# A change to a kernel

A Trainium2 kernel in raw Bass. Each change is traced through the code before it is run; then its result is given, and at the end why.

## The inputs

From the reference program:

~~~python
D_MODEL = 1024
BATCH = 1
SEQ = 256
DEPTH = 1
MEM_LEN = 256
POOL_WINDOWS = (2, 4, 8, 16)
POOL_GROUPS = 4
POOL_GROUP_DIM = D_MODEL // 8
POOL_DIM = POOL_GROUPS * POOL_GROUP_DIM
MLA_HEADS = 8
QK_NOPE_DIM = 128
QK_ROPE_DIM = 64
V_HEAD_DIM = 128
Q_LORA_RANK = 384
KV_LORA_RANK = 256
MLA_V_DIM = MLA_HEADS * V_HEAD_DIM
ROPE_THETA = 10000.0
Q_BLOCK = 128
XATTN_HEADS = 4
XATTN_HEAD_DIM = 128
XATTN_DIM = XATTN_HEADS * XATTN_HEAD_DIM
N_BRANCHES = 3
IN_SPLIT_SIZES = (POOL_DIM, Q_LORA_RANK, KV_LORA_RANK, QK_ROPE_DIM, XATTN_DIM, N_BRANCHES * D_MODEL)
D_IN = sum(IN_SPLIT_SIZES)
N_GROUPS = 4
EXPERTS_PER_GROUP = 8
N_EXPERTS = N_GROUPS * EXPERTS_PER_GROUP
TOP_K = 2
D_EXPERT = D_MODEL // 4
MOE_BLOCK = 128
RMS_EPS = 1e-6
NEG_INF = -1e30
N_HEADS = 16
HEAD_DIM = D_MODEL // N_HEADS
N_MIXERS = 2
CHUNK = 64
LEFT_CHUNKS = 8
BAND = (LEFT_CHUNKS + 1) * CHUNK
REL_CLIP = 128
N_REL = (CHUNK - 1) + REL_CLIP + 1
N_A_LAYERS = (DEPTH + N_MIXERS - 1) // N_MIXERS
def setup_inputs(seed=0):
    out = dict(first_inputs(seed))
    for name, value in second_inputs(seed + 1).items():
        if name != "x":
            out[name + "_2"] = value
    return out
def setup_inputs(seed=0):
    import zlib
    import numpy as np
    out = dict(_drawn_inputs(seed))
    spreads = {}
    factors = {'gate_b': 3.337,
     'mem_norm_g': 2.777,
     'b_router_group': 8.0,
     'b_router_expert': 2.71,
     'g_post_mix_2': 3.501,
     'g_pre_ffn_2': 3.595,
     'g_post_ffn_2': 4.84}
    for name, (base, spread) in spreads.items():
        noise = np.random.default_rng([zlib.crc32(name.encode()), seed]).standard_normal(out[name].shape)
        drawn = base * np.exp(spread * noise) if base else spread * noise
        out[name] = __import__('jax').numpy.asarray(drawn.astype(out[name].dtype))
    for name, factor in factors.items():
        out[name] = (out[name] * factor).astype(out[name].dtype)
    return out
~~~

## The kernel

This version passes the check below. Parts that the changes do not touch are left out, as marked.

~~~python
from contextlib import ExitStack
import numpy as np
import concourse.bass as bass
from concourse import mybir
F = mybir.dt.float32
FR = mybir.dt.float32r
B = mybir.dt.bfloat16
TAKEN_OFF = 1000.0
I32 = mybir.dt.int32
ALU = mybir.AluOpType
ACT = mybir.ActivationFunctionType
AX = mybir.AxisListType.X
# ... lines 13 to 63 left out
        self.semaphore, self.sems, self.value, self.real = semaphore, {}, {}, False
# ... lines 65 to 67 left out
    def up(self, name, *key):
        if name not in self.sems:
            self.sems[name] = self.semaphore("p_" + name.replace(" ", "_"))
        n = self.count[name] = self.count.get(name, 0) + 1
        assert self.real or (name, key) not in self.value, (name, key)
        self.value[name, key] = n
        self.latest = (self.sems[name], n)
        return self.sems[name], 1
    def at(self, name, *key):
        return (self.sems[name], self.value[name, key]) if self.real else (None, 1)
    def own(self):
        return self.latest
# ... lines 80 to 86 left out
class Piece:
    def __init__(self, unit, first, rows, k0, last):
        self.unit, self.first, self.rows, self.k0, self.last = unit, first, rows, k0, last
# ... lines 90 to 112 left out
        self.slot, self.before, self.nth = [0] * self.dense_end, [None] * self.dense_end, []
# ... lines 114 to 265 left out
def program(nc, ctx, x, xT, mem, memT, positions, gate_b, grow, w_route, b_route, rel_ext, cst, out, wt, dense,
# ... lines 267 to 272 left out
    up, at, own = points.up, points.at, points.own
# ... lines 274 to 279 left out
    H = sb("H", [P, 2, 1024])
# ... lines 281 to 288 left out
    X = sb("X", [P, 2, 1024])
    memory = H.rearrange("p i n -> p (i n)").rearrange("p (t n) -> p t n", t=8)
# ... lines 291 to 311 left out
    def rms(name):
        k = st[:, RMS[name]:RMS[name] + 8]
        return k[:, 0:4], k[:, 4:8]
# ... lines 315 to 329 left out
    vv = H
# ... lines 331 to 377 left out
    def slot_view(u):
# ... lines 379 to 383 left out
        else:
            v = (wide_slots + [t.rearrange("p a n -> p (a n)") for t in (gb, X)])[z - RAW - EXT][:, 0:k * n]
# ... lines 386 to 420 left out
    last = {key: run[-1] for key, run in wt.run.items()}
# ... lines 422 to 426 left out
    rr = rms("pre")[1][:, 2:4]
# ... lines 428 to 445 left out
    def sync(e, real):
# ... lines 447 to 506 left out
        xs, ov = (v.rearrange("a (i p) n -> p (a i) n", p=P) for v in (x, out))
        load("ident", C[:, 0:C_TRI], cst[:, 0:C_TRI])
        fetch(0)
        for c in range(4):
            load(f"mem{c}", memory[:, 2 * c:2 * c + 2, :], memT[c].rearrange("p (t n) -> p t n", t=2))
            for u in ((1, 2), (3, 4), (5,), (6,))[c]:
                fetch(u)
        load("cst", C[:, C_TRI:C_END], cst[:, C_TRI:C_END])
        load("pos", posi[:, :], positions)
        fetch(7)
        load("xT", x_turned, xT.rearrange("p (t n) -> p t n", t=8))
        fetch(8)
        load("mem", memory_rows, mem.rearrange("p (i n) -> p i n", i=2))
        fetch(9)
        load("x", X[:, :, :], xs)
        def first_unit(*key):
            return wt.pieces[wt.run[key][0]].unit
        def expert(n):
            if n == 3:
                e.wait_ge(*at("values", "m", 3))
            if n == 6:
                e.wait_ge(*at("piece", last["br", 2, 1]))
            if n == 8:
                e.wait_ge(*at("piece", last["gate", 1, 1]))
            if n == 11:
                e.wait_ge(*at("merged", 4, 1))
                e.wait_ge(*at("biased", 5, 1))
            if n == 12:
                e.wait_ge(*at("piece", last["br", 1, 1]))
            if n == 15:
                e.wait_ge(*at("turn", "merged", 4, 1))
                fetch_early_quarter()
            if n == 17:
                e.wait_ge(*at("piece", wt.half_use))
            if n == 20:
                e.wait_ge(*at("piece", last["out", 1]))
            if n == 23:
                for z in range(2):
                    fetch_early_half(z)
                e.wait_ge(*at("h2", 1))
            u = wt.dense_end + n
            if u == wt.parted[0]:
                fetch_parted()
            elif u == wt.last_up[0]:
                fetch_last_up()
            elif u in wt.joined:
                fetch_joined(u)
            elif u not in wt.leader and u not in wt.parted + wt.last_up:
                fetch(u)
        bias_at = {first_unit(*key) + k: n for n, (key, k) in enumerate((
            (("gate", 2, 0), 0), (("gate", 2, 1), 0), (("gate", 1, 0), 0), (("gate", 1, 1), 1), (("br", 1, 0), 1),
            (("br", 1, 1), 1)))}
        expert_at = {first_unit(*key) + k: n for n, (key, k) in enumerate((
            (("uv", 0), 0), (("gate", 2, 0), 0), (("gate", 2, 0), 1), (("gate", 1, 1), 1), (("br", 1, 0), 0),
            (("br", 1, 0), 1), (("br", 1, 1), 1), (("out", 0), 0), (("out", 0), 2), (("out", 0), 3)))}
        for u in range(10, wt.dense_end):
            if u in bias_at:
                gate_bias(bias_at[u])
            fetch(u)
            if u in expert_at:
                expert(expert_at[u])
        for n in range(10, wt.expert_end - wt.dense_end):
            expert(n)
        e.wait_ge(*at("counted"))
        flag_value = e.value_load(flag[0:1, 0:1], min_val=0, max_val=256)
        if real:
            with e.If(flag_value > limit):
                general_sync(e)
        for n in range(RAW):
            if n == 5:
                e.wait_ge(*released(max(u for u in range(wt.expert_end) if wt.slot[u] == RAW + EXT + BIG)))
                load("gfin", gb[:, 1, :], grow[0:1, :].to_broadcast([P, 1024]))
                load("pm", gb[:, 0, :], grow[1:2, :].to_broadcast([P, 1024]))
            fetch(wt.expert_end + n)
        e.wait_ge(*at("block 1", 1, 1))
        load("pf", gb[:, 1, :], grow[2:3, :].to_broadcast([P, 1024]))
        load("bias", bias, rel_ext)
        for u in range(wt.expert_end + RAW, len(wt.units)):
            fetch(u)
        for i in range(2):
# ... lines 587 to 592 stand in the diff
        e.wait_ge(*at("combined", 6))
        with e.Fori(0, 32) as n:
            e.wait_ge(f_go, 1)
            e.sem_clear(f_go)
            e.dma_start(wg_, w_gate_e[0, bass.ds(n, 1)].rearrange("e (p k) n -> p (e k n)", p=P)).then_inc(f_w, 16)
            e.dma_start(wu_, w_up_e[0, bass.ds(n, 1)].rearrange("e (p k) n -> p (e k n)", p=P)).then_inc(f_w, 16)
            e.dma_start(wd_.rearrange("p (k n) -> p k n", k=2),
                        w_down_e[0, bass.ds(n, 1)].rearrange("e (k p) n -> p (e k) n", p=P)).then_inc(f_w, 16)
        e.wait_ge(f_go, 1)
    def gate_pair(n):
        return 2 if n == 5 else 1
    def tensor(e, real):
        tenant = {}
        def enter(b, *freed):
            if tenant.get(b):
                e.wait_ge(*at(*tenant[b]))
            tenant[b] = freed
        def warm(n, b, src=None):
            src = C if src is None else src
            enter(b)
            for _ in range(n):
                e.matmul(bank[b][:, 0:P], src[:, 0:P], src[:, 0:P], start=True, stop=True)
        def turn(name, src, nt, banks, ready, freed="lo", only=None):
            n = 0
            for a in range(0, nt, 4) if only is None else only:
                for i in range(2):
                    k = min(4, nt - a)
                    b = banks[n]
                    n += 1
                    enter(b, freed, name, a, i)
                    for point in ready[i]:
                        e.wait_ge(*point)
                    for j in range(k):
                        t = e.transpose(bank[b][:, P * j:P * j + P], src[:, i, P * (a + j):P * (a + j) + P], ident)
                    t.then_inc(*up("turn", name, a, i))
        def turn_tiles(name, src, table, tiles, ready):
            for k in tiles:
                enter(table[k][0], "lo", name, k)
            for i in range(2):
                e.wait_ge(*ready[i])
                for k in tiles:
                    t = e.transpose(rows_at(table[k])[:, P * i:P * i + P], src[:, i, P * k:P * k + P], ident)
            t.then_inc(*up("turn", name, tiles[0]))
        def spread(name, b):
            enter(b, name, 0)
            e.wait_ge(*at("diag", name))
            for i in range(2):
                t = e.matmul(bank[b][:, P * i:P * i + P], ones, diag[:, P * i:P * i + P], start=True, stop=True)
            t.then_inc(*up("spread", name))
        def two_term(o, pairs, first, final, check=True):
            for n, (a, w) in enumerate(pairs):
                t = e.matmul(o, a, w, start=first and n == 0, stop=final and n == 2, skip_group_check=not check)
            return t
        def tokens(key, d, y, freed, ready=(), later=(), parts=False):
            cols = wt.units[wt.pieces[wt.run[key][0]].unit][1][1]
            for q in wt.run[key]:
                p = wt.pieces[q]
                h, l = halves(q)
                (yh, yl), t0 = (y[p.k0 // 4], p.k0 // 4 * 4) if parts else (y, 0)
                for point in ready if p.k0 == 0 else later if p.k0 == 4 else ():
                    e.wait_ge(*point)
                e.wait_ge(*at("wl", q))
                if p.k0 == 0:
                    enter(2 * d, *freed, 0)
                order = [(kk, i) for kk in range(p.rows) for i in range(2)]
                for kk, i in sorted(order, key=lambda s: s[1]) if p.last else order:
                    if (p.k0 + kk, i) == (0, 1):
                        enter(2 * d + 1, *freed, 1)
                    k, sl = p.k0 + kk, slice(P * i, P * i + P)
                    a, b = yh[:, k - t0, sl], yl[:, k - t0, sl]
                    t = two_term(bank[2 * d + i][:, 0:cols], ((a, h[:, kk]), (b, h[:, kk]), (a, l[:, kk])), k == 0,
                                 k == wt.total[key] - 1)
                    if p.last and (kk, i) == (p.rows - 1, 0):
                        t.then_inc(*up("piece", q, 0))
                t.then_inc(*up("piece", q))
                yield
        def features(key, b0, y, freed, ready=(), later=(), row=None):
            yh, yl = y
            m = wt.units[wt.pieces[wt.run[key][0]].unit][1][1] // P
            for q in wt.run[key]:
# ... lines 673 to 917 left out
        def turn_x1(a, i):
            for k in range(a, a + 4):
# ... lines 920 to 923 left out
                t = e.matmul(turned(k)[:, P * i:P * i + P], X[:, i, P * k:P * k + P], ident, start=(i == 0 and k % 2 == 0),
# ... lines 925 to 945 left out
        def gather(g):
            e.wait_ge(*at("sel", g))
            for a in range(2):
                enter(2 + a, ("XE dve", "XE act")[a], g)
                for kk in range(4 * a, 4 * a + 4):
                    for i in range(2):
                        t = e.matmul(bank[2 + a][:, P * (kk % 4):P * (kk % 4) + P], H[:, i, P * kk:P * kk + P],
# ... lines 953 to 960 left out
        def gather_first(n):
            if n < 2:
                enter(2 + n, "XE act", "part", 2 + n)
            for kk in (2 * n, 2 * n + 1):
                c = 256 * (n // 2) + P * (kk % 2)
                for i in range(2):
                    t = e.matmul(bank[2 + n % 2][:, c:c + P], H[:, i, P * kk:P * kk + P], hot[:, P * i:P * i + P],
# ... lines 968 to 1147 left out
        def r_values(k):
# ... lines 1149 to 1152 left out
            for i in range(2):
                for z in range(2):
                    h, o = 2 * k + z, 64 * z
                    pt, cols = PT4[h % 4], slice(P * i, 256)
                    t = e.matmul(bank[7][o:o + 64, cols], H[:, i, 64 * h:64 * h + 64], pt[:, 256 * i:256 * i + 256 - P * i],
# ... lines 1158 to 1173 left out
        def o_tile(k, *parts):
            wide(wt.run["o", k // 2][k % 2], "gained o", (mT[0][:, k, :], mT[1][:, k, :]), k == 0, k == 7,
# ... lines 1176 to 1186 left out
        for step, _ in enumerate(pairs("r", 16, r_scores, r_values)):
# ... lines 1188 to 1196 left out
        def turn_ffn(i, *tiles):
            for k in tiles:
                b = FFN_BANK[i][k]
                enter(b, "lo", "ffn", k, i)
                if k % 4 == 0:
                    e.wait_ge(*at("added", "o", i, k // 4))
                e.transpose(bank[b][:, P * i:P * i + P], X[:, i, P * k:P * k + P], ident).then_inc(*up("turn", "ffn", k, i))
# ... lines 1204 to 1234 left out
        def down_tile(c, k, *parts):
            wide(wt.run["fd", c][k], "gained out", (ah[c % 2][:, k, :], al[c % 2][:, k, :]), c == 0 and k == 0,
# ... lines 1237 to 1254 left out
    def general_tensor(e):
# ... lines 1256 to 1266 left out
        for n, (a, i) in enumerate((a, i) for a in (0, 4) for i in range(2)):
            for j in range(4):
                t = e.transpose(bank[4 + n][:, P * j:P * j + P], H[:, i, P * (a + j):P * (a + j) + P], ident)
# ... lines 1270 to 1294 left out
    def scalar(e, real):
# ... lines 1296 to 1316 left out
        def mean(name, i):
            ss = rms(name)[0]
# ... lines 1319 to 1398 left out
        for i in range(2):
            if i:
                e.wait_ge(*own())
            square(rms("mem")[0][:, i:i + 1], memory_rows[:, i, :], junk, "mem", i)
        split_to(13)
        e.wait_ge(*have("x"))
        for i in range(2):
            e.wait_ge(*(own() if i else at("squared", "mem", 1)))
            square(rms("x")[0][:, i:i + 1], X[:, i, :], junk, "x", i)
        e.wait_ge(*at("factor", "mem", 0))
        for i in range(2):
            e.wait_ge(*at("piece", last["mkv", 1]))
            e.activation(xv[:, i, :], bank[2 + i][:, :], ACT.Copy, scale=rms("mem")[1][:, i:i + 1]).then_inc(
# ... lines 1412 to 1415 left out
        for j in range(2):
            keep(xqT[:, 2 * j:2 * j + 2, :], two(4 + j), at("piece", last["xq"]), "xq", j)
        def latents():
            yield from stream("qd")
            for i in range(2):
                e.wait_ge(*(at("piece", last["qd"], 0) if i == 0 else at("piece", last["qd"])))
                e.wait_ge(*(own() if i else at("factor", "x", 0)))
                square(rms("q")[0][:, i:i + 1], bank[2 + i][:, 0:384], square_, "q", i, scale=rms("x")[1][:, i:i + 1])
# ... lines 1424 to 1426 left out
            for i in range(2):
                e.wait_ge(*at("piece", last["kvd"]))
                e.wait_ge(*at("squared", "q", 1) if i == 0 else own())
                square(rms("kv")[0][:, i:i + 1], bank[i][:, 0:256], square_, "kv", i, scale=rms("x")[1][:, i:i + 1])
# ... lines 1431 to 1442 left out
            for i in range(2):
                e.wait_ge(*(at("piece", last["pool"]) if i else at("piece", last["pool"], 0)))
                e.activation(uu[:, i, :], bank[2 + i][:, :], ACT.Copy, scale=rms("x")[1][:, i:i + 1]).then_inc(
# ... lines 1446 to 1448 left out
            for key, dst, name in (("uqn", qnT, "qn"), ("uk", knT, "kn")):
                for a in range(2):
                    yield from stream((key, a))
                    for j in range(2):
                        keep(dst[:, 4 * a + 2 * j:4 * a + 2 * j + 2, :], two(2 * (1 - a) + j), at("piece", last[key, a]),
# ... lines 1454 to 1460 left out
            for a in range(2):
                yield from stream(("uv", a))
                for i in range(2):
                    keep(vv[:, i, 512 * a:512 * a + 512], bank[2 * (1 - a) + i][:, :], at("piece", last["uv", a]), "v", a, i)
# ... lines 1465 to 1515 left out
        for c in range(2):
            for i in range(2):
# ... lines 1518 to 1520 left out
                square(rms("h2")[0][:, 2 * c + i:2 * c + i + 1], X[:, i, 512 * c:512 * c + 512], junk[:, 0:512], "h2", c, i)
        e.wait_ge(*at("turn", "x1", 4, 1))
        e.copy(x1T[3], bank[7][:, :].rearrange("p (j n) -> p j n", j=2)).then_inc(*up("x1T act", 6))
        e.wait_ge(*at("factor", "h2", 0))
        for i in range(2):
            e.activation(H[:, i, :].rearrange("p (k c) -> p k c", k=8), X[:, i, :].rearrange("p (c k) -> p k c", k=8), ACT.Copy,
                         scale=rms("h2")[1][:, i:i + 1]).then_inc(*up("h2", i))
# ... lines 1528 to 1581 left out
        for h in range(2):
            for i in range(2):
# ... lines 1584 to 1586 left out
                square(rms("fin")[0][:, 2 * h + i:2 * h + i + 1], bank[4 + 2 * h + i][:, :], junk, "fin", h, i)
            split_to(LATE + 3 + h)
        def keep_v(c):
            for i in range(2):
                e.wait_ge(*(at("piece", last["v", c]) if i else at("piece", last["v", c], 0)))
                if (c, i) == (0, 0):
                    e.wait_ge(*at("factors"))
                e.activation(H[:, i, 512 * c:512 * c + 512], bank[2 + i][:, :], ACT.Copy, scale=rr[:, i:i + 1]).then_inc(
# ... lines 1595 to 1608 left out
        for i in range(2):
            e.wait_ge(*at("block 1", 1, i))
            e.wait_ge(*(at("squared", "fin", 1, 1) if i == 0 else at("squared", "pre", 0)))
            square(rms("pre")[0][:, i:i + 1], X[:, i, :], junk, "pre", i)
# ... lines 1613 to 1616 left out
        for step, _ in enumerate(attention("r", 16, 384, causal_exps("r"), r_finish, 6, PT4)):
# ... lines 1618 to 1626 left out
        for i in range(2):
            for c in range(2):
# ... lines 1629 to 1633 left out
                square(rms("o")[0][:, 2 * c + i:2 * c + i + 1], bank[2 * c + i][:, :], junk, "o", c, i, scale=1 / 32)
# ... lines 1635 to 1642 left out
        for i in range(2):
            e.wait_ge(*at("added", "o", i, 1))
            e.wait_ge(*(at("squared", "ffn", 0) if i else at("squared", "o", "mean", 1)))
            square(rms("ffn")[0][:, i:i + 1], X[:, i, :], junk, "ffn", i, scale=1 / 32)
            if i == 0:
                split_to(q_o + AHEAD)
        for c in range(12):
            z = c % 2
            if c < 11:
# ... lines 1652 to 1654 left out
                e.wait_ge(*at("scaled gate", c, 0))
# ... lines 1656 to 1663 left out
        for i in range(2):
            for c in range(2):
                e.wait_ge(*(at("piece", q_f) if (i, c) == (1, 1) else at("piece", q_f, i, c)))
                e.wait_ge(*(at("squared", "ffn", 1) if (i, c) == (0, 0) else own()))
                square(rms("out")[0][:, 2 * c + i:2 * c + i + 1], bank[2 * c + i][:, :], junk, "out", c, i, scale=1 / 32)
# ... lines 1669 to 1681 left out
    def vector(e, real):
# ... lines 1683 to 1752 left out
            e.tensor_reduce(mx(h), v, AX, ALU.max, negate=True).then_inc(*up("step", "top", "x", h))
            e.wait_ge(*own())
            e.tensor_tensor(mx(h), mx(h), x_scale, ALU.mult).then_inc(*up("maximum", "x", h))
        def masked(name, h, scores, masks, scale):
            for i in range(2):
                t = e.tensor_tensor_reduce(causal_parts(S[h % 3])[i], causal_parts(scores)[i], masks[i], scale, -NEG,
                                           ALU.add, ALU.min, mx(h)[:, i:i + 1])
# ... lines 1760 to 1782 left out
        e.wait_ge(*at("factor", "mem", 0))
        spread("mem row", rms("mem")[1])
# ... lines 1785 to 1793 left out
        def latents():
            yield from stream("qd")
            yield
            e.wait_ge(*at("factor", "q", 0))
            for i in range(2):
                e.tensor_scalar(lat[:, i, :], bank[2 + i][:, 0:384], rms("q")[1][:, i:i + 1], rms("x")[1][:, i:i + 1],
# ... lines 1800 to 1803 left out
            e.wait_ge(*at("factor", "kv", 0))
            e.wait_ge(*at("sines"))
            for i in range(2):
                src, tm = bank[i], L3[2][:, 128 * i:128 * i + 128]
                factor = rms("x")[1][:, i:i + 1]
                e.tensor_scalar(lat2[:, i, :], src[:, 0:256], rms("kv")[1][:, i:i + 1], factor, ALU.mult, ALU.mult)
                x1, x2, ct, sn = src[:, 256:288], src[:, 288:320], cosb[:, i, :], sinb[:, i, :]
                e.scalar_tensor_tensor(tm[:, 0:32], x1, factor, ct, ALU.mult, ALU.mult)
                e.scalar_tensor_tensor(tm[:, 32:64], x2, factor, sn, ALU.mult, ALU.mult)
                e.scalar_tensor_tensor(tm[:, 64:96], x2, factor, ct, ALU.mult, ALU.mult)
                e.scalar_tensor_tensor(tm[:, 96:128], x1, factor, sn, ALU.mult, ALU.mult).then_inc(*up("roped k", i))
                e.wait_ge(*own())
                for z in (0, 64):
                    e.tensor_tensor(kr[:, i, z:z + 32], tm[:, 0:32], tm[:, 32:64], ALU.subtract)
                    t = e.tensor_tensor(kr[:, i, z + 32:z + 64], tm[:, 64:96], tm[:, 96:128], ALU.add)
# ... lines 1819 to 1832 left out
            for i in range(2):
# ... lines 1834 to 1839 left out
                e.wait_ge(*(at("piece", last["uqr"], 0) if i == 0 else at("piece", last["uqr"])))
# ... lines 1841 to 1853 left out
                e.tensor_tensor(o[:, :, 32:64], tc, td, ALU.add).then_inc(*up("q turns", i))
# ... lines 1855 to 1874 left out
        def gate(n):
            br, c = branches[n]
            q = last["gate", br, c]
            yield from stream(("gate", br, c))
            e.wait_ge(*have(f"gate{n % 2}", n // 2 + 1))
            for i, g in enumerate(gts[n // 5]):
# ... lines 1881 to 1883 left out
                e.scalar_tensor_tensor(g, bank[2 * gate_pair(n) + i][:, :], rms("x")[1][:, i:i + 1], gbt[n % 2], ALU.mult,
                                       ALU.add).then_inc(*up("biased", n, i))
        def branch(n):
            br, c = branches[n]
            q = last["br", br, c]
            yield from stream(("br", br, c))
            for i, g in enumerate(gts[n // 5]):
                m = merged[:, i, 512 * c:512 * c + 512]
                e.wait_ge(*at("tanh", n, i))
                e.tensor_scalar(g, g, 0.5, 0.5, ALU.mult, ALU.add).then_inc(*up("step", "gate", n, i))
# ... lines 1894 to 1896 left out
                if br:
                    e.wait_ge(*own())
                    e.tensor_tensor(m, m, g, ALU.add).then_inc(*up("merged", n, i))
# ... lines 1900 to 1929 left out
        def first_residual(c, i):
            xs = X[:, i, 512 * c:512 * c + 512]
            e.wait_ge(*(at("piece", last["out", c], 0) if i == 0 else at("piece", last["out", c])))
            e.tensor_tensor(xs, xs, bank[2 * c + i][:, :], ALU.add).then_inc(*up("x1", c, i))
# ... lines 1934 to 1953 left out
        e.wait_ge(*at("factor", "h2", 0))
        for i in range(2):
            e.wait_ge(*at("logits", i))
            e.scalar_tensor_tensor(L[:, i, :], bank[i][:, 0:36], rms("h2")[1][:, i:i + 1], brow, ALU.mult, ALU.add).then_inc(
# ... lines 1958 to 1967 left out
        for i in range(2):
            t = e.scalar_tensor_tensor(EM[:, i, :].rearrange("p (g k) -> p g k", g=4),
                                       OG[:, i, :].unsqueeze(2).to_broadcast([P, 4, 8]), tm_[:, i, :],
                                       el[:, i, :].rearrange("p (g k) -> p g k", g=4), ALU.subtract, ALU.add)
# ... lines 1972 to 1994 left out
        def weigh():
            e.wait_ge(*at("route exp"))
            for i in range(2):
                t = e.tensor_tensor_reduce(W[:, i, :], E32[:, i, :], M[:, i, :], 1.0, 0.0, ALU.mult, ALU.add, sm[:, i, :])
# ... lines 1999 to 2085 left out
        for b in (6, 7):
            e.wait_ge(*own())
            e.tensor_copy(MOT[:, 512 * (b - 4):512 * (b - 4) + 512], bank[b][:, :]).then_inc(*up("MOT dve", b))
        def two_of(v):
            return v.rearrange("p (j n) -> p j n", j=2)
        def keep_q(c):
            e.wait_ge(*at("piece", last["q", c]))
            e.scalar_tensor_tensor(qT[:, 2 * c:2 * c + 2, :], bank[0][:, :].rearrange("p (j n) -> p j n", j=2), 0.125,
                                   krow.unsqueeze(1).to_broadcast([P, 2, 256]), ALU.mult, ALU.mult).then_inc(
                                       *up("kept q", c, 0))
        def keep_k(c):
            e.wait_ge(*at("piece", last["k", c]))
            e.tensor_tensor(kT[:, 2 * c:2 * c + 2, :], bank[1][:, :].rearrange("p (j n) -> p j n", j=2),
                            krow.unsqueeze(1).to_broadcast([P, 2, 256]), ALU.mult).then_inc(*up("kept k", c, 0))
        def later_projections():
            for key, c in QKV[3:9]:
                yield from stream((key, c))
                (keep_q if key == "q" else keep_k)(c)
            yield from stream(QKV[9])
        def r_soften(h):
            e.wait_ge(*at("scores", "r", h // 2))
            if h == 0:
                e.wait_ge(*at("bias masked"))
            masked("r", h, bank[4 + h % 2], (bias[:, h, 128:256], bias[:, h, :]), -1.0)
        def r_finish(h):
            if h % 2:
                k = h // 2
                e.wait_ge(*at("out hi", "r", k))
                e.tensor_tensor(mT[1][:, k, :], bank[7][:, 0:256],
                                mT[0][:, k, :].bitcast(F), ALU.subtract).then_inc(*up("finished", "r", k))
        first = stream(("q", 0))
        next(first)
        e.wait_ge(*at("piece", last["q", 0]))
        e.tensor_scalar(qT[:, 0:2, :], two_of(bank[0][:, :]), 0.125, None, ALU.mult).then_inc(*up("kept q", 0, 0))
        whole(first)
        e.wait_ge(*have("gfin"))
        e.wait_ge(*at("factor", "fin", 0))
        for i in range(2):
            for h in range(2):
                cols = slice(512 * h, 512 * h + 512)
                e.scalar_tensor_tensor(X[:, i, cols], bank[4 + 2 * h + i][:, :], rms("fin")[1][:, i:i + 1], gb[:, 1, cols],
                                       ALU.mult, ALU.mult).then_inc(*up("block 1", h, i))
        first = stream(("k", 0))
        next(first)
        e.wait_ge(*at("piece", last["k", 0]))
        e.tensor_copy(kT[:, 0:2, :], two_of(bank[1][:, :])).then_inc(*up("kept k", 0, 0))
        for i in range(2):
            e.wait_ge(*at("factor", "pre", i))
        e.tensor_tensor(rr, rms("fin")[1][:, 0:2], rms("pre")[1][:, 0:2], ALU.mult).then_inc(*up("factors"))
        e.wait_ge(*own())
        spread("krow", rr)
        whole(first)
        first = stream(("v", 0))
        next(first)
        next(first)
        spread_row("krow", 6)
        for v, name in ((qT, "kept q"), (kT, "kept k")):
            v = v[:, 0:2, :]
            e.tensor_tensor(v, v, krow.unsqueeze(1).to_broadcast([P, 2, 256]), ALU.mult).then_inc(*up(name, 0, 1))
        whole(first)
        fill = later_projections()
        next(fill)
        for step, _ in enumerate(attention("r", 16, r_soften, causal_parts, r_finish, (1,))):
            if step < 12:
                for _ in range(FILL_B[step]):
                    next(fill, None)
            if step == 11:
                whole(fill)
            if step in TILE_AT:
                k = TILE_AT[step]
                split_to(wt.run["o", k // 2][k % 2] + (AHEAD if k < 6 else AHEAD - 1))
        def low_ffn(i, tiles):
            sl = slice(P * i, P * i + P)
            for k in tiles:
                e.wait_ge(*at("hi", "ffn", k, i))
                e.scalar_tensor_tensor(hT[1][:, k, sl], bank[FFN_BANK[i][k]][:, sl], G[:, G_FFN2 + k:G_FFN2 + k + 1],
                                       hT[0][:, k, sl].bitcast(F), ALU.mult, ALU.subtract).then_inc(*up("lo", "ffn", k, i))
        def add_normed(name, row, ready):
            e.wait_ge(*ready)
            def gained(i, c):
# ... lines 2166 to 2176 stand in the diff
            added(0, 0)
            gained(1, 0)
            added(0, 1)
            gained(1, 1)
            if name == "o":
                low_ffn(0, range(4))
# ... lines 2183 to 2189 stand in the diff
        low_ffn(1, range(4, 8))
        split_to(wt.run["o", 3][1] + AHEAD)
        def summed(name, c, q, dst, banks):
            e.wait_ge(*at("piece", q))
            for j, b in enumerate(banks):
                e.tensor_reduce(dst[:, j, :], bank[b][:, :].rearrange("p (z n) -> p n z", z=2), AX, ALU.add).then_inc(
                    *up("summed " + name, c, j))
        rows = krow.unsqueeze(1).to_broadcast([P, 2, 256])
        def summed_gate(c):
            if c:
                e.wait_ge(*at("al", c - 1))
            summed("gate", c, last["fg", c], two_of(S[0]), (4, 5))
        def scaled_gate(c):
            e.wait_ge(*at("summed gate", c, 1))
            e.tensor_tensor(two_of(S[0]), two_of(S[0]), rows, ALU.mult).then_inc(*up("scaled gate", c, 0))
        for c in range(12):
            z = c % 2
            if c < 11:
                whole(stream(("fg", c)))
                summed_gate(c)
                if c:
                    scaled_gate(c)
                else:
                    e.wait_ge(*at("factor", "ffn", 1))
                    spread("ffn row", rms("ffn")[1])
                whole(stream(("fu", c)))
                if c == 0:
                    spread_row("ffn row", 2)
                    scaled_gate(c)
                summed("up", c, last["fu", c], two_of(S[1]), (6, 7))
                e.wait_ge(*own())
                e.wait_ge(*at("silu", c, 0))
                e.tensor_tensor(S[1], S[0], S[1], ALU.mult).then_inc(*up("a", c, 0))
                e.wait_ge(*at("ah", c))
                e.tensor_tensor(al[z].rearrange("p k n -> p (k n)"), S[1], ah[z].rearrange("p k n -> p (k n)").bitcast(F),
                                ALU.subtract).then_inc(*up("al", c))
            if c:
                whole(stream(("fd", c - 1)))
        add_normed("out", 1, have("pf"))
    def general_vector(e):
        e.wait_ge(*at("combined", 6))
        for b in range(4, 8):
            t = e.tensor_copy(MOT[:, 512 * (b - 4):512 * (b - 4) + 512], bank[b][:, :])
        t.then_inc(f_m, 1)
        e.wait_ge(f_t, 1)
        for h in range(2):
            for i in range(2):
                t = e.tensor_copy(MO[:, i, 512 * h:512 * h + 512], bank[4 + 2 * h + i][:, :])
        t.then_inc(f_m, 1)
        e.wait_ge(f_m, 2)
        e.tensor_copy(WC, W).then_inc(f_end, 1)
        e.wait_ge(f_end, 1)
        e.sem_clear(f_end)
        with e.Fori(0, 32):
            e.sem_inc(f_go, 1)
            e.wait_ge(f_s, 1)
            e.sem_clear(f_s)
            e.tensor_tensor(AG, AG, bank[1][:, :].rearrange("p (k n) -> p k n", k=2), ALU.mult).then_inc(f_a, 1)
            e.wait_ge(f_y, 1)
            e.sem_clear(f_y)
            for i in range(2):
                for c in range(2):
                    o = MO[:, i, 512 * c:512 * c + 512]
                    e.scalar_tensor_tensor(o, bank[2 + 2 * i + c][:, :], WC[:, i, 0:1], o, ALU.mult,
                                           ALU.add).then_inc(f_end, 1)
            e.tensor_copy(WD[:, :, 0:31], WC[:, :, 1:32]).then_inc(f_end, 1)
            e.wait_ge(f_end, 5)
            e.tensor_copy(WC[:, :, 0:31], WD[:, :, 0:31]).then_inc(f_end, 1)
            e.wait_ge(f_end, 6)
            e.sem_clear(f_end)
        e.sem_inc(f_go, 1)
        e.sem_inc(f_done, 2)
        e.wait_ge(f_back, 1)
    def gpsimd(e, real):
        def root(name, i, width, n=1, more=False):
            ss, r = rms(name)
            if more:
                e.tensor_tensor(ss[:, i:i + n], ss[:, i:i + n], ss[:, i + 2:i + 2 + n], ALU.add).then_inc(*up("pool step", "sum", name, i))
                e.wait_ge(*own())
            e.tensor_scalar(ss[:, i:i + n], ss[:, i:i + n], 1.0 / width, EPS, ALU.mult, ALU.add).then_inc(
                *up("pool step", "mean", name, i))
            e.wait_ge(*own())
            e.tensor_tensor(r[:, i:i + n], ss[:, i:i + n], half[:, 0:n], ALU.pow).then_inc(*up("factor", name, i))
        e.memset(zeros, 0.0).then_inc(*up("zeroed"))
        e.memset(half, -0.5).then_inc(*up("pool step", "half"))
        e.wait_ge(*have("ident"))
        e.tensor_tensor(G[:, G_MIX2:G_MIX2 + 8], G[:, G_MIX2:G_MIX2 + 8], G[:, G_FIN:G_FIN + 8], ALU.mult).then_inc(
            *up("gains"))
        e.wait_ge(*own())
        e.wait_ge(*have("pos"))
        e.wait_ge(*have("cst"))
        e.tensor_copy(posf, posi[:, :]).then_inc(*up("pool step", "angle", "positions"))
        e.wait_ge(*own())
        for i in range(2):
            t = e.tensor_scalar(fr[0][:, i, :], C[:, C_INVF:C_INVF + 32], posf[:, i:i + 1], None, ALU.mult)
        t.then_inc(*up("pool step", "angle", "raw"))
        for f, shift in ((0, 0.25), (1, 0.0)):
            o = cs[:, f, :, :]
            e.wait_ge(*own())
            e.tensor_scalar(fr[1], fr[0], float(1 / (2 * np.pi)), shift, ALU.mult, ALU.add).then_inc(*up("pool step", "angle", f, "turns"))
            for c in (MAGIC, -MAGIC):
                e.wait_ge(*own())
                e.tensor_scalar(fr[1], fr[1], c, None, ALU.add).then_inc(*up("pool step", "angle", f, c))
            for n, c in enumerate((TWO_PI_1, TWO_PI_2, TWO_PI_3)):
                if f == 1 and n == 2:
                    e.wait_ge(*at("squared", "mem", 1))
                    root("mem", 0, 1024, 2)
                e.wait_ge(*own())
                e.tensor_scalar(fr[2], fr[1], -c, None, ALU.mult).then_inc(*up("pool step", "angle", f, n, "part"))
                e.wait_ge(*own())
                e.tensor_tensor(o, fr[2], fr[0] if n == 0 else o, ALU.add).then_inc(*up("pool step", "angle", f, n))
            if f == 0:
                e.wait_ge(*own())
                e.tensor_scalar(o, o, float(np.pi / 2), None, ALU.add).then_inc(*up("pool step", "angle", f, "cosine"))
            e.wait_ge(*own())
            e.tensor_scalar(o, o, PI_IN, -PI_IN, ALU.min, ALU.max).then_inc(*(up("angles") if f else up("pool step", "angle", f, "in")))
        e.tensor_copy(tri_b, tri).then_inc(*up("pool step", "whole numbers"))
        e.wait_ge(*own())
        e.memset(one_b, 1.0).then_inc(*up("pool step", "narrow"))
        for name, width in (("x", 1024), ("q", 384), ("kv", 256)):
            e.wait_ge(*at("squared", name, 1))
            root(name, 0, width, 2)
            if name == "x":
                e.wait_ge(*own())
                e.tensor_scalar(x_scale, rms("x")[1][:, 0:2], float(128 ** -0.5), None, ALU.mult).then_inc(*up("x scale"))
        e.wait_ge(*at("squared", "h2", 1, 1))
        root("h2", 0, 1024, 2, more=True)
        e.wait_ge(*at("squared", "fin", 1, 1))
        root("fin", 0, 1024, 2, more=True)
        for i in range(2):
            e.wait_ge(*at("squared", "pre", i))
            root("pre", i, 1024)
        e.wait_ge(*have("bias"))
        e.memset(bias[0:64, :, 192:256], NEG).then_inc(*up("bias masked"))
        def root_of_means(name, i, eps):
            ss, r = rms(name)
            e.wait_ge(*at("squared", name, 0, i))
            e.tensor_scalar(ss[:, i:i + 1], ss[:, i:i + 1], eps, None, ALU.add).then_inc(*up("half mean", name, i))
            e.wait_ge(*at("squared", name, "mean", i))
            e.tensor_tensor(r[:, i:i + 1], ss[:, i + 2:i + 3], half[:, 0:1], ALU.pow).then_inc(*up("factor", name, i))
        for i in range(2):
            root_of_means("o", i, EPS)
        ss, r = rms("ffn")
        for i in range(2):
            e.wait_ge(*at("squared", "ffn", i))
            e.tensor_scalar(ss[:, i:i + 1], ss[:, i:i + 1], EPS, None, ALU.add).then_inc(*up("pool step", "mean", "ffn", i))
            e.wait_ge(*own())
            e.tensor_tensor(r[:, i:i + 1], ss[:, i:i + 1], half[:, 0:1], ALU.pow).then_inc(*up("factor", "ffn", i))
        e.tensor_scalar(ss[:, 2:4], ss[:, 0:2], EPS, None, ALU.mult).then_inc(*up("pool step", "eps of out"))
# ... lines 2339 to 2344 stand in the diff
        engine_program(Counting(), False)
    points.real = True
    block = ctx.enter_context(nc.Block())
    @block.sync
    def _(e):
        points.begin()
        sync(e, True)
    @block.tensor
    def _(e):
        points.begin()
        tensor(e, True)
    @block.scalar
    def _(e):
        points.begin()
        scalar(e, True)
    @block.vector
    def _(e):
        points.begin()
        vector(e, True)
    @block.gpsimd
    def _(e):
        points.begin()
        gpsimd(e, True)
def kernel(**inputs):
    import concourse.bacc as _bacc
    from concourse import mybir as _mybir
    from concourse.bass_utils import run_bass_kernel_spmd as _run
    a = {k: np.ascontiguousarray(v) for k, v in inputs.items()}
    def cols(*names):
        return np.ascontiguousarray(np.concatenate([a[n].reshape(-1, P).T for n in names], axis=1))
    def gains(*names):
        return np.ascontiguousarray(np.concatenate([cols(*names), a["ffn_norm_g"].reshape(P, 8)], axis=1))
    c, a["cst_pool"] = shape_constants()
    c[:, C_G:C_G + G_END] = gains("mix_norm_g", "mem_norm_g", "q_norm_g", "kv_norm_g", "pool_scale", "g_pre_mix_2",
                                  "g_pre_ffn_2", "ffn_norm_g", "final_norm_g")
    rel = a["rel_bias_2"][0]
    rel_ext = np.concatenate([np.repeat(rel[:, 191:192], 127, axis=1), rel[:, ::-1], np.repeat(rel[:, 0:1], 65, axis=1)],
                             axis=1)
    rel_ext = np.stack([rel_ext[:, 127 - p:383 - p] for p in range(P)])
    route = np.concatenate([a["w_router_group"][0], a["w_router_expert"][0]], axis=1)
    wt = weights(a)
    arrays = {
        "x": a["x"], "xT": np.ascontiguousarray(a["x"][0].T.reshape(8, P, 256).transpose(1, 0, 2)).reshape(P, 2048),
        "mem": np.ascontiguousarray(a["mem"][0].reshape(2, P, 1024).transpose(1, 0, 2)).reshape(P, 2048),
        "memT": np.ascontiguousarray(a["mem"][0].T.reshape(4, 2, P, 256).transpose(0, 2, 1, 3)).reshape(4, P, 512),
        "positions": np.ascontiguousarray(a["positions"].reshape(2, P).T), "gate_b": a["gate_b"],
        "w_gate_e": a["w_gate_e"], "w_up_e": a["w_up_e"], "w_down_e": a["w_down_e"],
        "grow": np.ascontiguousarray(np.stack([a["final_norm_g"], a["g_post_mix_2"][0], a["g_post_ffn_2"][0]])),
        "w_route": np.ascontiguousarray(route.reshape(8, P, 36).transpose(1, 0, 2)).reshape(P, 288),
        "b_route": np.ascontiguousarray(np.concatenate([a["b_router_group"], a["b_router_expert"]], axis=1)),
        "rel_ext": np.ascontiguousarray(rel_ext), "cst": c, "dense": wt.laid(),
    }
    nc = _bacc.Bacc("TRN2", target_bir_lowering=False, num_devices=1, dynamic_dma_scratch_size=1024)
    args = [nc.dram_tensor(f"in_{n}", v.shape, _mybir.dt.from_np(v.dtype), kind="ExternalInput").ap()
            for n, v in arrays.items()]
    args.append(nc.dram_tensor("out_0", (1, 256, 1024), _mybir.dt.float32, kind="ExternalOutput").ap())
    build(nc, wt, *args)
    r = _run(nc, [{f"in_{n}": v for n, v in arrays.items()}], core_ids=[0])
    return r.results[0]["out_0"]
~~~

## The check

Each version is built for the chip and then run in the instruction-level simulator with its race detector on. The run must end, and the outputs must be finite and agree with the reference within bounds. A version can fail by a data race, a semaphore race, a deadlock, NaN or inf, wrong values, a read of memory that it has not written, or a refusal by the build. The simulator fills memory that was never written with NaN and refuses most reads of bytes that still belong to an earlier tile. The race detector takes semaphore waits and drains, with what follows from them, as order. Queue order serves between TensorE's matmuls and transposes, except in the row-tile case below; on another engine it does not order a compute instruction's write after an earlier compute instruction's read, whatever the distance. It also counts as data races, when nothing orders them, two engines on one PSUM bank and 32-partition quadrant, reads included; two matmuls from different row tiles of one tiling mode into one bank and quadrant; and two Pool instructions in which different Q7 cores both read or both write the same 16 partitions, the cores being counted from each operand's start partition. A wait on an engine's compute instruction covers its earlier compute instructions. Most reads of SBUF or PSUM bytes last written under another tensor's name are refused, padding included.

## Change 1, to the kernel above

~~~diff
--- before.py
+++ after.py
@@ -587,6 +587,8 @@
             for c in range(2):
                 cols = slice(512 * c, 512 * c + 512)
                 e.wait_ge(*at("added", "out", i, c))
+                if (i, c) == (1, 1):
+                    e.wait_ge(*at("added", "out", "last"))
                 load("out", ov[:, i, cols], X[:, i, cols])
         e.wait_ge(s_load["out"], 64)
     def general_sync(e):
@@ -2166,11 +2168,11 @@
                 e.wait_ge(*at("squared", name, c, i))
                 e.tensor_tensor(H[:, i, 512 * c:512 * c + 512], bank[2 * c + i][:, :],
                                 gb[:, row, 512 * c:512 * c + 512], ALU.mult).then_inc(*up("gained " + name, i, c))
-            def added(i, c):
-                xs = X[:, i, 512 * c:512 * c + 512]
+            def added(i, c, n=512):
+                xs = X[:, i, 512 * c:512 * c + n]
                 e.wait_ge(*at("gained " + name, i, c))
                 e.wait_ge(*at("factor", name, i))
-                e.scalar_tensor_tensor(xs, H[:, i, 512 * c:512 * c + 512], rms(name)[1][:, i:i + 1], xs, ALU.mult,
+                e.scalar_tensor_tensor(xs, H[:, i, 512 * c:512 * c + n], rms(name)[1][:, i:i + 1], xs, ALU.mult,
                                        ALU.add).then_inc(*up("added", name, i, c))
             gained(0, 0)
             gained(0, 1)
@@ -2183,7 +2185,7 @@
             added(1, 0)
             if name == "o":
                 low_ffn(0, range(4, 8))
-            added(1, 1)
+            added(1, 1, 256 if name == "out" else 512)
         add_normed("o", 0, have("pm"))
         low_ffn(1, range(4))
         split_to(wt.run["o", 3][1] + 2)
@@ -2339,6 +2341,13 @@
         e.wait_ge(*own())
         for i in range(2):
             root_of_means("out", i, ss[:, 2 + i:3 + i])
+        last = X[:, 1, 768:1024]
+        e.wait_ge(*at("gained out", 1, 1))
+        e.wait_ge(*at("factor", "out", 1))
+        e.tensor_scalar(H[:, 1, 768:1024], H[:, 1, 768:1024], rms("out")[1][:, 1:2], None, ALU.mult).then_inc(
+            *up("pool step", "last scaled"))
+        e.wait_ge(*own())
+        e.tensor_tensor(last, last, H[:, 1, 768:1024], ALU.add).then_inc(*up("added", "out", "last"))
     programs = (tensor, vector, scalar, gpsimd, sync)
     for engine_program in programs:
         points.begin()
~~~

### Trace

1. The hunks, in order.
   - Sync: before the `(1, 1)` output DMA there is an extra `e.wait_ge(*at("added", "out", "last"))`. It touches semaphore `p_added` and the read of `X[:, 1, 512:1024]`.
   - Vector, `added(i, c, n=512)`: the width becomes a parameter, on `X`, `H` and `p_added`.
   - Vector, `added(1, 1, 256 if name == "out" else 512)`: the last call for "out" covers columns 512 to 767 only.
   - Pool: after `root_of_means("out", ...)`, two new instructions work on `H[:, 1, 768:1024]` and `X[:, 1, 768:1024]`, with a wait on "gained out" (1, 1), a wait on "factor" (out, 1), an increment of `p_pool_step`, and an increment of `p_added` under the key ("out", "last").

2. Column cover. For "out", row tile 1, half 1, Vector writes 512:768 and Pool writes 768:1024. Together these are the old 512 columns, with no overlap and no gap. For "o" the width stays 512, since `name == "out"` is false. The arithmetic is `H * factor + X` in two fp32 steps instead of one instruction, so the intended values hold within rounding.

3. Operands of the Pool instructions. Both work on SBUF fp32 tensors over 128 partitions; neither touches PSUM. The scalar `rms("out")[1][:, 1:2]` is a [P, 1] pointer, a form Pool already uses with `posf[:, i:i + 1]`. All operands start at partition 0, so each Q7 core keeps its own 16 partitions. Legal.

4. Does the local name `last` in `gpsimd` hide the outer dictionary `last` from an earlier use? Assigning it makes it local throughout the function. The printed Pool body has no `last[...]` before the assignment, and the nested `root` and `root_of_means` use none. This closes.

5. Are Pool's inputs ready?
   - `H[:, 1, 768:1024]` is written by `gained(1, 1)` on Vector, which carries `.then_inc(*up("gained " + name, i, c))`. Pool waits on exactly that point.
   - The factor comes from `root_of_means("out", 1, ...)` on Pool itself, and `e.wait_ge(*at("factor", "out", 1))` waits for its completion.
   - Between the scaling and the add stands `e.wait_ge(*own())`, and `latest` is then the "last scaled" point on `p_pool_step`.
   - The write to `H` 768:1024 meets Vector's reads of `H` at 0:512 and 512:768 only.
   
   This closes.

6. Is the write to `X[:, 1, 768:1024]` after its older readers and writer? Vector's `added(1, 1)` of "o" precedes `gained(1, 1)` of "out" on the Vector queue, and a wait on an engine's compute instruction covers its earlier compute instructions. Scalar's square for "ffn" is waited on by Pool in the loop over `at("squared", "ffn", i)`. The PE transposes of `X` for "ffn" stand before the last down matmuls, and Scalar's "out" squares wait on piece `q_f`; `gained` waits on those squares. This closes.

7. Now the semaphore. `up` takes the name alone: `if name not in self.sems: self.sems[name] = self.semaphore(...)`, and it returns `self.sems[name], 1`. The key takes no part in choosing the semaphore. So `up("added", name, i, c)` on Vector and `up("added", "out", "last")` on Pool increment one semaphore, `p_added`. Is there ordering between the two?

8. Vector's increments by hand. "o" gives four, taking the value to 4. For "out" the order is `gained(0,0)`, `gained(0,1)`, `added(0,0)` to 5, `gained(1,0)`, `added(0,1)` to 6, `gained(1,1)`, `added(1,0)` to 7, `added(1,1)` to 8. Pool's increment needs `gained(1,1)` and factor 1. Nothing in Pool waits for `added(1,0)` or `added(1,1)`, and nothing in Vector waits for Pool's add. Pool's increment may therefore arrive as the seventh, the eighth or the ninth.

9. What value does the ("out", "last") wait take? `n = self.count[name] = self.count.get(name, 0) + 1`. The body of `begin` is left out. It is called before each engine's program in both passes. If counts start again per engine, Pool's point has value 1; if they carry on from Vector, the point has value 9. Both readings are tested.

10. Value 1: the wait `p_added >= 1` is satisfied by Vector's first "o" addition long before. Sync then waits for 8, which eight Vector increments give without Pool, or seven Vector increments and Pool's give. In the first case the DMA of `X[:, 1, 512:1024]` may start before Pool's add to 768:1024 finishes. In the second it may start before Vector's add to 512:768 finishes. Value 9: the last DMA is safe, since all nine increments are needed, but step 11 still stands.

11. The wait before the `(1, 0)` DMA is `p_added >= 7`. Six Vector increments plus Pool's meet it just as seven Vector increments do. In that case `load("out", ov[:, 1, 0:512], X[:, 1, 0:512])` starts while `added(1, 0)` is still writing. Whichever value step 9 gives, this wait can be met by different increments. That is a semaphore race by the code itself.

12. Are the waits for 5 and 6 touched? Pool's increment follows `gained(1,1)`, which covers `added(0,0)` and `added(0,1)`. Those two counts are already in by then, so both waits are sound. The tensor and Scalar waits on "added" for "o" lie at values up to 4, also before Pool's increment.

13. Other names, for comparison: Pool uses "pool step" where Vector uses "step", and "XE dve" stands beside "XE act". Each printed name thus belongs to one engine. The new ("out", "last") point breaks that.

14. Deadlock: the total on `p_added` is nine, and the largest value waited for is 8 or 9, so no wait is unreachable. No new cycle arises: Pool waits on Vector's `gained` and Vector waits on Pool's earlier factor. The run ends.

15. Ranking. Data race: possible under step 10 or 11, and dependent on whether Vector or Pool finishes first. Semaphore race: present on every schedule, since two unordered engines increment `p_added` under a wait for 7 and a wait for 8. Wrong values come only after either. The semaphore fault is the certain one, and the early DMA read follows from it. The forecast is a semaphore race on `p_added`, with a data race on `X` as the alternative report.

Verdict before the run: it fails with a semaphore race (chance of passing: 3 in 100).

### Result

The version failed with a semaphore race.

~~~text
SemaphoreRace: Pool (I-8104) increments semaphore 217:p_added from 8 to 9 and is not ordered after SP (I-466)'s wait for it >= 7, which can be met by DVE (I-7972) (incremented it to 7) and also by this update: on hardware the wait may pass after either.
~~~

## Trying a fix

Step 11 finds it: the wait of SP (I-466) for `p_added` >= 7 is met by DVE (I-7972) or Pool (I-8104), whose 8 to 9 is unordered after it. Pool needs its own counter; its existing `pool step` serves without another semaphore.

~~~diff
--- before.py
+++ after.py
@@ -589,5 +589,5 @@
                 e.wait_ge(*at("added", "out", i, c))
                 if (i, c) == (1, 1):
-                    e.wait_ge(*at("added", "out", "last"))
+                    e.wait_ge(*at("pool step", "added", "out", "last"))
                 load("out", ov[:, i, cols], X[:, i, cols])
         e.wait_ge(s_load["out"], 64)
@@ -2348,5 +2348,5 @@
             *up("pool step", "last scaled"))
         e.wait_ge(*own())
-        e.tensor_tensor(last, last, H[:, 1, 768:1024], ALU.add).then_inc(*up("added", "out", "last"))
+        e.tensor_tensor(last, last, H[:, 1, 768:1024], ALU.add).then_inc(*up("pool step", "added", "out", "last"))
     programs = (tensor, vector, scalar, gpsimd, sync)
     for engine_program in programs:
~~~

Vector alone now raises `p_added` to 8, so the waits for 7 and 8 name its own additions. Sync also waits for Pool's final `pool step`, which follows that engine's earlier steps, before the `(1, 1)` load. The key is new and no semaphore is added. The remaining risk is a hidden race on `H` or `X` through left-out lines; the printed waits order the known readers, so a pass is likely. Chance of passing: 90 in 100.

The patched version passed the check.

The pass confirms that the semaphore race is gone and no second fault shows; the patched version was not run on a chip. The patch cures the fault: Vector's and Pool's final additions stay unordered against each other, and no part of the change is given up. "Pool needs its own counter" is too strong for the reported race: a Pool wait on Vector's `added(1, 1)` would also have closed the waits for 7 and 8. Whether the ("out", "last") wait on `p_added` would then cover Pool's addition rests on the left-out body of `begin`.

## Why change 1 failed

For a wait for at least a count, where each increment is 1 as on `p_added`, an increment that it did not count must be ordered after the wait or after the increments that the wait counted. The message names only the first of these orders; Pool's increment has neither, even though it came late in that run. Before the change, Vector's queue supplied that order, as the printed increments of `p_added` were all Vector's.

A run on the chip could give wrong output: the output DMA of `X[:, 1, 0:512]` could start before `added(1, 0)` has written it (not run). The Trainium skill's overview describes the engines as parallel and synchronized only through semaphores.

The trace in hindsight. The forecast was right. Steps 7, 8 and 11 decided it, and they hold. Step 12 holds as well: Pool's increment is ordered after those that the waits for 5 and 6 count.

Step 9 rests on the left-out body of `begin`, and step 10 follows both readings. The message does not print the value of the ("out", "last") wait, so the failing version's early read of columns 512 to 1023 stays open; the patched version removes the question with a point on `pool step`. Step 13's general claim names two name pairs, and other uses are left out.

To carry over. When work moves from one engine to another, check whether the new increment shares a semaphore with the old engine's increments, and whether every increment that a wait did not count is ordered after that wait or after the increments that it counted.
